# A change to a kernel

A Trainium2 kernel in raw Bass. Each change is traced through the code before it is run; then its result is given, and at the end why.

## The inputs

From the reference program:

~~~python
D_MODEL = 1024
BATCH = 1
SEQ = 1024
DEPTH = 1
DEC_BATCH = 8
DEC_SEQ = 4
PAST_LEN = 1024
PAGE_SIZE = 128
HEAD_DIM = 64
MIX_W = D_MODEL
N_HEADS = MIX_W // HEAD_DIM
H_FOX = N_HEADS // 2
H_NSA = N_HEADS - H_FOX
NSA_KV = 2
NSA_GH = H_NSA // NSA_KV
FOX_W = H_FOX * HEAD_DIM
NSA_W = H_NSA * HEAD_DIM
KV_W = NSA_KV * HEAD_DIM
CMP_LEN = 32
CMP_STRIDE = 16
CMP_HID = 4 * HEAD_DIM
SEL_LEN = 64
N_SELECT = 16
WINDOW = 512
Q_BLOCK = 128
N_BUCKETS = 32
MAX_DISTANCE = 128
D_FF = ((8 * D_MODEL // 3 + 127) // 128) * 128
CONV_W = 3
FORGET_BIAS = 4.0
IN_COLS = 3 * FOX_W + H_FOX + NSA_W + 6 * KV_W + 3 * H_NSA
EPS = 1e-6
NEG = -1e30
TINY = 1e-30
FORCE_SCORE = 1e4
SCALE = HEAD_DIM ** -0.5
kernel_name = 'hymba_fox_nsa_convffn_step'
_drawn_inputs = setup_inputs
def setup_inputs(seed: int = 0) -> dict:
    key = jax.random.key(seed)
    ks = jax.random.split(key, 24)
    n_pages = PAST_LEN // PAGE_SIZE
    n_used = DEC_BATCH * n_pages
    n_pool = n_used + max(1, n_used // 4)
    w_buf = min(WINDOW, PAST_LEN)
    def nrm(k, shape, s=1.0):
        return s * jax.random.normal(k, shape, jnp.float32)
    page_table = jax.random.permutation(ks[0], n_pool)[:n_used].reshape(DEC_BATCH, n_pages).astype(jnp.int32)
    return {
        'x_prompt': nrm(ks[1], (BATCH, SEQ, D_MODEL)),
        'x_sample': nrm(ks[2], (DEC_BATCH, DEC_SEQ, D_MODEL)),
        'cache_fox_kv': nrm(ks[3], (DEPTH, n_pool, PAGE_SIZE, 2, H_FOX, HEAD_DIM)),
        'cache_fox_logf': jax.nn.log_sigmoid(FORGET_BIAS + nrm(ks[4], (DEPTH, n_pool, PAGE_SIZE, H_FOX))),
        'cache_nsa_kv': nrm(ks[5], (DEPTH, n_pool, PAGE_SIZE, 4, NSA_KV, HEAD_DIM)),
        'state_win_kv': nrm(ks[6], (DEPTH, DEC_BATCH, w_buf, 2, NSA_KV, HEAD_DIM)),
        'state_conv': nrm(ks[7], (DEPTH, DEC_BATCH, CONV_W - 1, D_FF)),
        'page_table': page_table,
        'norm1_g': 1.0 + nrm(ks[8], (DEPTH, D_MODEL), 0.05),
        'w_in': nrm(ks[9], (DEPTH, D_MODEL, IN_COLS), D_MODEL ** -0.5),
        'b_forget': FORGET_BIAS + nrm(ks[10], (DEPTH, H_FOX), 0.1),
        'cmp_pos': nrm(ks[11], (DEPTH, 2, CMP_LEN, HEAD_DIM), 0.1),
        'cmp_w1': nrm(ks[12], (DEPTH, 2, CMP_LEN * HEAD_DIM, CMP_HID), (CMP_LEN * HEAD_DIM) ** -0.5),
        'cmp_b1': nrm(ks[13], (DEPTH, 2, CMP_HID), 0.01),
        'cmp_w2': nrm(ks[14], (DEPTH, 2, CMP_HID, HEAD_DIM), CMP_HID ** -0.5),
        'out_norm_g': 1.0 + nrm(ks[15], (DEPTH, MIX_W), 0.05),
        'w_out': nrm(ks[16], (DEPTH, MIX_W, D_MODEL), MIX_W ** -0.5),
        'norm2_g': 1.0 + nrm(ks[17], (DEPTH, D_MODEL), 0.05),
        'w_gu': nrm(ks[18], (DEPTH, D_MODEL, 2 * D_FF), D_MODEL ** -0.5),
        'conv_w': nrm(ks[19], (DEPTH, CONV_W, D_FF), CONV_W ** -0.5),
        'conv_b': nrm(ks[20], (DEPTH, D_FF), 0.01),
        'w_down': nrm(ks[21], (DEPTH, D_FF, D_MODEL), D_FF ** -0.5),
        'rel_bias': nrm(ks[22], (N_BUCKETS, H_NSA), 0.3),
        'final_norm_g': 1.0 + nrm(ks[23], (D_MODEL,), 0.05),
    }
def setup_inputs(seed=0):
    import zlib
    import numpy as np
    out = dict(_drawn_inputs(seed))
    spreads = {}
    factors = {'cmp_b1': 6.128, 'conv_b': 8.0}
    for name, (base, spread) in spreads.items():
        noise = np.random.default_rng([zlib.crc32(name.encode()), seed]).standard_normal(out[name].shape)
        drawn = base * np.exp(spread * noise) if base else spread * noise
        out[name] = jnp.asarray(drawn.astype(out[name].dtype))
    for name, factor in factors.items():
        out[name] = (out[name] * factor).astype(out[name].dtype)
    return out
~~~

## The kernel

This version passes the check below. Parts that the changes do not touch are left out, as marked.

~~~python
import math
from contextlib import ExitStack
import numpy as np
import concourse.bass as bass
from concourse import mybir
F32 = mybir.dt.float32
BF16 = mybir.dt.bfloat16
FR = mybir.dt.float32r
I32 = mybir.dt.int32
ALU = mybir.AluOpType
ACT = mybir.ActivationFunctionType
AX = mybir.AxisListType.X
ds = bass.ds
P = 128
D = 1024
T = 1024
NB, NQ = 8, 4
NS = NB * NQ
# ... lines 19 to 21 left out
HD = 64
H = 8
G = 2
GH = H // G
# ... lines 26 to 28 left out
NC = T // NSTR - 1
NSEL = T // HD + 1
WIN = 512
NBK = 32
FF = 2816
NF = FF // P
EPS = 1e-6
NEG = -1e30
C_QF, C_KF, C_VF, C_F, C_QN, C_NSA, C_WIN, C_GATE, C_END = 0, 512, 1024, 1536, 1544, 2056, 2568, 2824, 2848
# ... lines 38 to 44 stand in the diff
    def __init__(self, eng, sem):
        self.eng, self.sem, self.done, self.at = eng, sem, 0, 0
    def enter(self, i, per):
        self.at, self.k, self.per = self.done + i * per, 0, per
# ... lines 49 to 51 left out
        self.at, self.k = self.done, 0
# ... lines 53 to 72 left out
    def sb(self, name, shape, dt=F32):
        return self.stack.enter_context(self.nc.sbuf_tensor(name, shape, dt))
# ... lines 75 to 78 left out
    def sem(self, name):
        self.sems.append(self.nc.alloc_semaphore(name))
        return self.sems[-1]
    def block(self):
        return self.stack.enter_context(self.nc.Block())
def split(ph, name, shape):
    return ph.sb(f"{name}_hi", shape, FR), ph.sb(f"{name}_lo", shape, FR)
# ... lines 86 to 91 left out
def front(c):
# ... lines 93 to 95 left out
    seqs = lambda b: first_seq[b + 1] - first_seq[b]
    turn_of = lambda q: next((b, 1, q - first_seq[b], 1) for b in range(NBAT) if first_seq[b] <= q < first_seq[b + 1])
    steps = [(b, k, a) for b in range(NBAT) for k in range(2) for a in range(2)]
    turns = [(b, k, s, half) for b in range(NBAT) for k in range(2) for s in range(seqs(b)) for half in range(2)]
    number = {t: n for n, t in enumerate(turns)}
    during = {m: [] for m in range(-1, len(steps))}
    for b in range(NBAT):
        for k in range(2):
            mine = [t for t in turns if t[0:2] == (b, k)]
            m = 4 * b + 2 * k - 2
            if m < 0:
                during[-1] += mine
            else:
                during[m] += mine[:SB]
                during[m + 1] += mine[SB:]
    last_of = lambda b, k: number[b, k, seqs(b) - 1, 1] + 1
    with Phase(nc) as ph:
        ro = ph.sb("ro_rows", [H, 383])
        oh = ph.sb("oh_prompt", [NBK + 1, 383])
        rel = ph.sb("rel_diff", [NBK, NBK + 1])
        one_last = ph.sb("one_last", [NBK + 1, 1])
# ... lines 117 to 133 stand in the diff
        hs = ph.sb("cmp_hidden", [P, 4, SB * G * 64])
        NPOOL = d["cache_fox_logf"].shape[1]
        lpool = ph.sb("logf_pool", [NPOOL, P, H])
# ... lines 137 to 140 left out
        tr = [ph.ps(f"cmp_tr{i}", [P, 512]) for i in range(2)]
        hid = [ph.ps(f"cmp_hid{i}", [P, 512]) for i in range(2)]
        out = ph.ps("cmp_out", [P, 2, 512])
# ... lines 144 to 149 stand in the diff
        s_id = ph.sem("fills")
        s_pe = ph.sem("table_products")
        s_v = ph.sem("table_copies")
# ... lines 153 to 156 left out
        s_small = ph.sem("cmp_small_loaded")
        s_lf = ph.sem("logf_pool_loaded")
        s_pid = ph.sem("page_ids_wide_loaded")
        s_pos = ph.sem("cmp_pos_loaded")
        s_tl = ph.sem("wide_tables_loaded")
# ... lines 162 to 165 left out
        s_wd = ph.sem("cmp_w1_split")
        s_px = ph.sem("pos_turned")
        s_pad = ph.sem("cmp_pads_zeroed")
        s_ph = ph.sem("pos_rounded")
        s_ps = ph.sem("pos_split")
# ... lines 171 to 180 stand in the diff
        s_kv = ph.sem("cmp_out_copied")
        s_lt = ph.sem("logf_pages_transposed")
        s_cum = ph.sem("sample_cum")
        block = ph.block()
        w1_d = d["cmp_w1"][0]
        def load_rows(eng, which, q, part):
# ... lines 187 to 191 left out
            for i in range(4):
                p = 4 * part + i
                side = slice((p % 2) * 64, (p % 2) * 64 + 64)
                src = d["cache_nsa_kv"][0, ds(pages[i], 1)].rearrange("a (n r) w g e -> (a n) r (w g) e", r=2)
                for r in range(2):
                    eng.dma_start(rows[q % SB][side, p // 2, :, r, :], src[:, r, 0:4, :]).then_inc(s_rows[part][q % SB], 16)
        def load_w1(eng, n):
            k, half = n // 2, n % 2
            if n >= 2:
                eng.wait_ge(s_wd, n - 1)
            eng.dma_start(raw[n % 2][:, :, :], w1_d[k].rearrange("(j p) n -> p j n", p=P)[:, 8 * half:8 * half + 8, :]).then_inc(s_raw[n % 2], 16)
        @block.sync
        def _(sp):
# ... lines 205 to 208 left out
            sp.wait_ge(s_pt, 48)
            for q in range(seqs(0)):
                load_rows(sp, mybir.EngineType.SP, q, 0)
# ... lines 212 to 229 stand in the diff
            sp.wait_ge(s_v, 6)
            sp.dma_start(d["rep_d"], ro[:, :].rearrange("h (a n) -> h a n", a=1).to_broadcast([H, P, 383])).then_inc(s_st, 16)
            sp.dma_start(c.misc[:, :], d["c_misc"]).then_inc(s_ms, 16)
            sp.dma_start(c.smisc[:, :], d["c_smisc"]).then_inc(s_ms, 16)
            sp.wait_ge(s_st, 16)
            for h in range(H):
# ... lines 236 to 242 stand in the diff
            sp.dma_start(c.wr[0][:, :, :], d["w_in"][0].rearrange("(k p) n -> p k n", p=P)[:, :, C_VF:C_VF + 512]).then_inc(c.s_wr[0], 16)
            sp.wait_ge(s_hid, FIRST_DONE)
# ... lines 245 to 250 left out
        def _(pool):
            pool.memset(c.ident[:, :], 0.0).then_inc(s_id, 1)
            pool.memset(rbx[:, :, :, :, :], 0.0).then_inc(s_id, 1)
            pool.wait_ge(s_id, 2)
            pool.affine_select(out=c.ident[:, :], in_=c.ident[:, :], compare_op=ALU.not_equal, fill=1.0, base=0,
                               pattern=[[-1, P]], channel_multiplier=1).then_inc(s_id, 1)
            pool.memset(c.one[:, :], 1.0).then_inc(s_id, 1)
# ... lines 258 to 279 left out
        def _(pe):
            def turn(t):
                b, k, s, half = t
                n = number[t]
                q = first_seq[b] + s
                if k == 0 and half == 0:
                    pe.wait_ge(s_rows[0][q % SB], 128 * (q // SB + 1))
                    pe.wait_ge(s_rows[1][q % SB], 128 * (q // SB + 1))
                if n >= 2:
                    pe.wait_ge(s_lo, n - 1)
                for g in range(G):
                    for a in range(2):
                        at = g * 256 + a * P
                        part = rows[q % SB][:, 2 * half + a, 2 * k + g, :, :].rearrange("p r e -> p (r e)")
                        ins = pe.transpose(tr[n % 2][:, at:at + P], part, c.ident[:, :])
# ... lines 295 to 304 stand in the diff
                    pe.wait_ge(s_g, m - 1)
                for j in range(16):
                    if b == 0 and a == 0 and j == 0:
# ... lines 308 to 316 stand in the diff
                    ins = pe.matmul(dst, wt[1], x[0], start=False, stop=(j == 15))
                    if j % 4 == 1 and between:
                        turn(between.pop(0))
# ... lines 320 to 347 stand in the diff
                if b == 1:
                    pe.wait_ge(s_cum, 1)
                for g in range(G):
                    for a in range(2):
                        rhs = hs[:, a, 0:S * G * 64].rearrange("p (s g n) -> p s g n", s=S, g=G)[:, :, g, :]
                        pe.matmul(out[g * HD:(g + 1) * HD, 0, 0:S * 64].rearrange("p (s n) -> p s n", s=S), w2[:, 0, a, :], rhs,
                                  start=(a == 0), stop=(a == 1))
                for s in range(S):
                    for g in range(G):
                        for a in range(2):
                            at = (s * G + g) * 64
                            ins = pe.matmul(out[0:64, 1, at:at + HD], hs[:, 2 + a, at:at + 64], w2[:, 1, a, :],
                                            start=(a == 0), stop=(a == 1))
                ins.then_inc(s_o, 1)
            def tables():
                pe.wait_ge(s_ld, 16 * 4)
# ... lines 364 to 377 stand in the diff
            def gathered():
                pe.wait_ge(s_lf, 16)
                pe.wait_ge(s_oh, 2)
                pe.wait_ge(s_v, 6)
                for h in range(H):
# ... lines 383 to 401 stand in the diff
                    pe.wait_ge(s_lc, 1)
                    pe.wait_ge(s_kv, 1)
                    for p in range(PAGES):
                        ins = pe.transpose(out[0:NB * H, p // 4, (p % 4) * P:(p % 4 + 1) * P], lf[:, p, :], c.ident[:, :])
# ... lines 406 to 412 left out
        def _(act):
            def round_w1(n):
                k, half = n // 2, n % 2
                act.wait_ge(s_raw[n % 2], 16 * (n // 2 + 1))
                act.activation(w1[0][:, k, 8 * half:8 * half + 8, :], raw[n % 2][:, :, :], ACT.Copy).then_inc(s_wh, 1)
            def round_rows(t):
                b, k, s, half = t
                n = number[t]
                if b:
                    act.wait_ge(s_hid, 4 * (b - 1) + 2 * k + 2)
                act.wait_ge(s_tr, n + 1)
                act.activation(kept(xt[k][0], s, half), turned(n), ACT.Copy).then_inc(s_hi, 1)
            def gelu(m):
# ... lines 426 to 451 stand in the diff
                    round_rows(t)
                gelu(m)
# ... lines 454 to 459 left out
        def _(dve):
            def rest_w1(n):
                k, half = n // 2, n % 2
                at = np.s_[:, k, 8 * half:8 * half + 8, :]
                dve.wait_ge(s_wh, n + 1)
                dve.tensor_tensor(w1[1][at], raw[n % 2][:, :, :], w1[0][at], ALU.subtract).then_inc(s_wd, 1)
            def rest_rows(t):
                b, k, s, half = t
# ... lines 468 to 473 stand in the diff
                dve.tensor_copy(c.kc[:, first_seq[b]:first_seq[b] + S, :], out[:, 0, 0:S * 64].rearrange("p (s n) -> p s n", s=S))
                dve.tensor_copy(c.vc[:, first_seq[b]:first_seq[b] + S, :], out[0:64, 1, 0:S * P].rearrange("p (s n) -> p s n", s=S)).then_inc(s_kv, 1)
            dve.wait_ge(s_id, 5)
            for k in range(2):
                for t in xt[k]:
                    for s in range(SB):
                        ins = dve.tensor_copy(t[:, s, :, :, 64:CP], c.zero[:, :].to_broadcast([P, G * 8 * (CP - 64)])
# ... lines 481 to 513 stand in the diff
            dve.tensor_scalar(pidf[:, :], pidf[:, :], pno[0:NPOOL, 0:1], None, ALU.is_equal).then_inc(s_oh, 1)
            for m in range(2, len(steps)):
# ... lines 516 to 521 stand in the diff
                    dve.wait_ge(s_lg, 1)
                    dve.tensor_copy(lf[:, :, :].rearrange("n p (b h) -> n p b h", b=NB),
                                    ps_row[:, :].rearrange("n (h b p) -> n p b h", h=H, b=NB)).then_inc(s_lc, 1)
                if m == 6:
                    dve.wait_ge(s_lt, 1)
                    dve.tensor_tensor_scan(c.cum[0:64, 0:T], c.one[0:64, :].to_broadcast([64, T]),
# ... lines 528 to 535 left out
def far_end(c):
    nc = c.nc
    at = nc.sbuf_top
    def place(name, shape, dt=F32):
        nonlocal at
        at -= 4 * math.prod(shape[1:])
        return nc.alloc_sbuf_tensor_at(name, shape, dt, offset=at)
    c.wr = [place(f"w_rows{i}", [P, KD, 512]) for i in range(2)]
    end = at
    c.ws1 = tuple(place(f"w_rows_split1_{n}", [P, KD, 512], FR) for n in ("hi", "lo"))
    at = end
# ... lines 547 to 577 left out
def project(c):
# ... lines 579 to 593 left out
    steps = [(ci, t) for ci in range(4) for t in range(NR)] + [(ci, x) for ci in (4, 5) for x in range(12)]
# ... lines 595 to 619 left out
    with Phase(nc) as ph:
        ph.far("w_rows_split1_place", [P, 2, KD, 512])
        c.at_kr = nc.sbuf_base
        ws = [split(ph, "w_rows_split0", [P, KD, 512]), c.ws1]
        c.kr = [nc.alloc_sbuf_tensor_at(f"fox_k_pages{i}", [P, QB, 2, 512], F32, offset=c.at_kr + i * 4 * QB * 2 * 512) for i in range(2)]
# ... lines 625 to 659 left out
        def split_store(eng, n, name, sems):
            j, a, m = third(ksteps[n])
            at = np.s_[j * P:(j + 1) * P, a * CH:a * CH + m]
# ... lines 663 to 666 left out
        def _(sp):
            sp.dma_start(w[1][:, :, :], w_in[:, :, C_KF:C_KF + 512]).then_inc(s_w[1], 16)
            for t in range(4, NR):
                sp.wait_ge(s_xn, t - 3)
                src = d["x_prompt"][0, t * P:(t + 1) * P, :] if t < NT else d["x_sample"].rearrange("b q n -> (b q) n")
                sp.dma_start(x[t % 4][0:ROWS[t], :], src).then_inc(c.s_x1[t % 4], 16)
# ... lines 673 to 705 left out
        def _(pe):
            def turn_x(t):
# ... lines 708 to 711 left out
                for k in range(KD):
                    ins = pe.transpose(ntp[t % 2][:, k, 0:rows], xn[t % 2][0:rows, k * P:(k + 1) * P], c.ident[0:rows, 0:rows])
                ins.then_inc(s_nt, 1)
            def transposes(n):
# ... lines 716 to 722 left out
                for j in range(nb):
                    ins = pe.transpose(tp[n % 2][:, j, 0:rows], z[s % 3][0:rows, c0 + j * P:c0 + (j + 1) * P],
                                       c.ident[0:rows, 0:rows])
                ins.then_inc(s_tr, 1)
            def product(s):
# ... lines 728 to 732 left out
                for k in range(KD):
                    if t == 0 and k % KP == 0:
                        pe.wait_ge(s_lo, PIECES * ci + k // KP + 1)
                    if rowwise[s]:
                        rows = ROWS[t]
                        ins = split_products(pe, acc[s % 2][0:rows, 0:width(ci)], c.hT, ws[ci % 2], np.s_[:, k, t * P:t * P + rows],
# ... lines 739 to 760 left out
        def _(act):
            def copy(t):
                act.wait_ge(s_nt, t + 1)
                act.activation(c.hT[0][:, :, t * P:t * P + ROWS[t]], ntp[t % 2][:, :, 0:ROWS[t]], ACT.Copy).then_inc(s_nh, 1)
            def rounded(ci, pieces):
# ... lines 766 to 768 left out
                for k in pieces:
                    at = np.s_[:, k * KP:(k + 1) * KP, 0:width(ci)]
                    act.activation(ws[ci % 2][0][at], w[ci % 2][at], ACT.Copy).then_inc(s_hi, 1)
            def evacuated(s):
# ... lines 773 to 786 left out
                if rowwise[s]:
                    rows = ROWS[t]
                    act.activation(z[s % 3][0:rows, 0:width(ci)], acc[s % 2][0:rows, 0:width(ci)], ACT.Copy).then_inc(s_z, 1)
# ... lines 790 to 799 left out
            for s, (ci, t) in enumerate(steps):
# ... lines 801 to 818 left out
                if s == FIRST_Q + 5:
                    act.wait_ge(s_la, 2)
                    act.activation(fl[:, :, 1, :], fl[:, :, 2, :], ACT.Ln, bias=1.0).then_inc(s_la, 1)
# ... lines 822 to 824 left out
        def _(dve):
# ... lines 826 to 829 left out
            def rest(t):
                dve.wait_ge(s_nh, t + 1)
                at = np.s_[:, :, t * P:t * P + ROWS[t]]
                dve.tensor_tensor(c.hT[1][at], ntp[t % 2][:, :, 0:ROWS[t]], c.hT[0][at], ALU.subtract).then_inc(s_nl, 1)
            def rests(ci, pieces):
                for k in pieces:
                    at = np.s_[:, k * KP:(k + 1) * KP, 0:width(ci)]
                    dve.wait_ge(s_hi, PIECES * ci + k + 1)
                    dve.tensor_tensor(ws[ci % 2][1][at], w[ci % 2][at], ws[ci % 2][0][at], ALU.subtract).then_inc(s_lo, 1)
            def hi_lo(n, hi, lo, src):
# ... lines 840 to 843 left out
                dve.tensor_copy(hi, src).then_inc(s_kh, 1)
                dve.wait_ge(s_kh, sum(kept(m) for m in range(n + 1)))
                dve.tensor_tensor(lo, src, hi, ALU.subtract).then_inc(s_kt, 1)
            def key_copies(n):
# ... lines 848 to 860 left out
                else:
                    dst = {"k_fox": c.kf_new[:, :, :], "nsa": c.ks_new[:, :, :], "win": c.kw_new[:, :, :]}[kind]
                    dve.tensor_copy(dst, tp[n % 2][:, 0:nb, 0:rows]).then_inc(s_kt, 1)
# ... lines 864 to 871 left out
            for s, (ci, t) in enumerate(steps):
# ... lines 873 to 897 left out
                if s == FIRST_Q + 6:
# ... lines 899 to 901 left out
                    dve.tensor_tensor(fl[:, :, 3, :], fl[:, :, 0, :], fl[:, :, 1, :], ALU.subtract).then_inc(s_lf, 1)
# ... lines 903 to 919 left out
        def _(pool):
            def key_store(n):
# ... lines 922 to 933 left out
                for w_ in range(2):
                    if kind == "k_fox":
                        dst = d["kf_d"][w_].rearrange("(j s) d n -> (s d) j n", s=2)[:, :, t * P:(t + 1) * P]
                        pool.dma_start(dst, kt[n % 2][w_][:, :, :]).then_inc(s_ks[n % 2], 16)
                    else:
                        dst = d["ks_d" if kind == "nsa" else "kw_d"][w_].rearrange("g d n -> (g d) n")[:, t * P:(t + 1) * P]
                        pool.dma_start(dst, kt[n % 2][w_][:, 0, :]).then_inc(s_ks[n % 2], 16)
            n = 0
            for s, (ci, t) in enumerate(steps):
# ... lines 943 to 947 left out
                if ci < 4 and (kind != "win" or t >= NT - WIN // P):
                    cols = 256 if kind == "win" else 512
                    pool.dma_start(out[kind](t, cols), z[s % 3][0:ROWS[t], 0:cols]).then_inc(s_o[s % 3], 16)
# ... lines 951 to 990 left out
    at = (4 * B + k) * 2 * QB
# ... lines 992 to 994 left out
def load_page(c, eng, page, rows, w, sem):
    src = c.d["cache_fox_kv"][0, ds(page, 1)].rearrange("a n w h e -> (a n) w (h e)")
    eng.dma_start(rows, src[:, w, :]).then_inc(sem, 16)
# ... lines 998 to 1002 left out
def sample_attention(c):
# ... lines 1004 to 1008 left out
    with Phase(nc) as ph:
        kr = c.kr
        vr = [t[:, :, :].rearrange("p (s g) n -> p s g n", s=QB) for t in c.wr]
        w1 = [t[:, :, :].rearrange("p a (b n) -> p (a b) n", b=2) for t in c.wr]
# ... lines 1013 to 1022 left out
        hs = ph.sb("cmp_hidden_p", [P, 4, G * NC])
# ... lines 1024 to 1027 left out
        prow = prs[:, 0:NT * 256].rearrange("p (t n) -> p t n", t=NT)
        prn = [ph.sb(f"probs_new{i}", [QR, QB, NQ]) for i in range(2)]
        pT = [ph.sb(f"probs_T{i}", [P, PAGES * QR]) for i in range(2)]
        xt = [t[:, :].rearrange("p (g f n) -> p g f n", g=G, f=8) for t in pT]
# ... lines 1032 to 1045 left out
        S = ph.ps("s_ps", [P, 3 * 512])
        C = ph.ps("c_ps", [P, 512])
        O = ph.ps("o_ps", [P, 512])
# ... lines 1049 to 1096 left out
        def _(sp):
# ... lines 1098 to 1109 left out
            sp.dma_start(prow[:, :, :], d["nsa_kv_p"][0, 0].rearrange("(t p) w g e -> p t (w g e)", p=P)[:, :, 0:256]).then_inc(s_pl, 16)
# ... lines 1111 to 1129 left out
            for half in range(2):
                cols = slice(half * T // 2, (half + 1) * T // 2)
                for g in range(G):
                    sp.dma_start(c.ca_q[g * HD:(g + 1) * HD, :, cols],
                                 d["qn_d"][g * GH:(g + 1) * GH, :, cols].rearrange("h e n -> e h n")).then_inc(c.s_cq[half], 16)
# ... lines 1135 to 1138 left out
        def _(pool):
# ... lines 1140 to 1150 left out
            def load_selected(B):
                for a in range(4):
                    v = pages_of(c, mybir.EngineType.Pool, B, a)
                    for s in range(QB):
                        for g in range(2):
                            src = d["cache_nsa_kv"][0, ds(v[s][g], 1)].rearrange("a n w g e -> (a n) (w g e)")
                            pool.dma_start(sel[:, s, 2 * a + g, :], src[:, 256:512]).then_inc(s_sl, 16)
# ... lines 1158 to 1174 left out
        def _(pe):
# ... lines 1176 to 1191 left out
            def prompt_hidden(k):
                copied(("p", k, 1))
                pe.wait_ge(c.s_w1[k], 16)
                for a in range(2):
                    m = 2 * k + a
                    dst = (O, C)[k][:, a * G * NC:(a + 1) * G * NC].rearrange("p (g n) -> p g n", g=G)
# ... lines 1198 to 1221 left out
            def fox_scores(B, k):
# ... lines 1223 to 1225 left out
                cols = slice(k * 256, (k + 1) * 256)
# ... lines 1227 to 1275 left out
            def turn(B, kind):
                x = event(B, kind)
                pe.wait_ge(s_ex, x + 1)
                for m in range(1 if kind == "w" else 2):
                    n = number[kind, B, m]
                    free(n)
                    for j in range(4):
                        p = 4 * m + j
                        ins = pe.transpose(tr[n % 2][:, j * P:(j + 1) * P], pr[x % 2][:, p * P:(p + 1) * P], c.ident[:, :])
                    ins.then_inc(s_tr, 1)
                pe.wait_ge(s_pn, x + 1)
                pe.transpose(C[0:QB * NQ, 320:320 + QR], prn[x % 2][:, :, :].rearrange("p s q -> p (s q)"), c.ident[:, :]).then_inc(s_tn, 1)
# ... lines 1288 to 1338 left out
            def cmp_turn(B):
                pe.wait_ge(s_cp, B + 1)
                pe.transpose(C[0:NC, 64:64 + QR], pc[:, :], c.ident[:, :]).then_inc(s_ct, 1)
# ... lines 1342 to 1415 left out
        def _(act):
            def copy(tags):
                for tag in tags:
                    n = number[tag]
                    if n % 2 == 1:
                        act.wait_ge(s_tr, n + 1)
                        act.activation(target(tag), tr[1][:, :].rearrange("p (j n) -> p j n", j=4), ACT.Copy).then_inc(s_ev[1], 1)
            def probs(B, kind):
# ... lines 1424 to 1426 left out
                act.activation(pr[x % 2][:, 0:n], S[:, 0:n], ACT.Exp, bias=nm[:, x:x + 1], accum_out=sm[:, x:x + 1]).then_inc(s_ex, 1)
# ... lines 1428 to 1435 left out
            for k in range(2):
                for m in (2 * k, 2 * k + 1):
                    act.wait_ge(s_pk, 2 * k + 2)
                    act.activation(hs[:, m, :], (O, C)[k][:, (m - 2 * k) * G * NC:(m - 2 * k + 1) * G * NC], ACT.Gelu_apprx_tanh, bias=c.b1[:, m:m + 1]).then_inc(s_pg, 1)
            for B in range(2):
                act.wait_ge(s_cm, B + 1)
                act.activation(pc[:, :], sc[:, :], ACT.Exp, bias=nm[:, 6 + B:7 + B], accum_out=sm[:, 6 + B:7 + B]).then_inc(s_ce, 1)
# ... lines 1443 to 1453 left out
        def _(dve):
# ... lines 1455 to 1492 left out
            def fox_max(B):
# ... lines 1494 to 1496 left out
                dve.tensor_reduce(nm[:, x:x + 1], S[:, 0:T + NQ], AX, ALU.max, negate=True).then_inc(s_mx, 1)
            def selected_max(B):
# ... lines 1499 to 1505 left out
                dve.tensor_reduce(nm[:, x:x + 1], S[:, 0:T + NQ], AX, ALU.max, negate=True).then_inc(s_mx, 1)
            def window_max(B):
# ... lines 1508 to 1512 left out
                dve.tensor_reduce(nm[:, x:x + 1], S[:, 0:WIN + NQ], AX, ALU.max, negate=True).then_inc(s_mx, 1)
# ... lines 1514 to 1568 left out
            for g in range(G):
                rows, cols = slice(g * HD, g * HD + NC), slice(g * HD, (g + 1) * HD)
# ... lines 1571 to 1596 left out
class AttentionInputs:
# ... lines 1598 to 1604 left out
        self.raw = {kind: [ph.nc.alloc_sbuf_tensor_at(f"pa_v_{kind}_raw{u}", [P, NT, 2, HD], F32, offset=at_v + (2 * n + u) * 2 * NT * HD * 4)
                           for u in range(2)] for n, kind in enumerate(kinds) if n}
# ... lines 1607 to 1616 left out
        self.bias = {kind: [ph.sb(f"pa_bias_{kind}{i}", [P, self.width[kind]]) for i in range(2)] for kind in kinds}
# ... lines 1618 to 1621 left out
        for w_ in range(2):
# ... lines 1623 to 1626 left out
        for w_ in range(2):
# ... lines 1628 to 1630 left out
    def load_fox_bias(self, sp, d, h, u):
        sp.dma_start(self.bias["fox"][u][:, :], d["nc_d"][ds(h, 1), :].to_broadcast([P, T])).then_inc(self.s_fb[u], 16)
# ... lines 1633 to 1636 left out
    def load_first(self, sp, d, u):
# ... lines 1638 to 1640 left out
        for n, kind in enumerate(("sel", "win")):
            src = d["nsa_kv_p"][0, 0, :, 3, u, :] if kind == "sel" else d["vw_d"][:, u * HD:(u + 1) * HD]
# ... lines 1643 to 1646 left out
        for kind, src in (("sel", "ks_d"), ("win", "kw_d")):
# ... lines 1648 to 1656 left out
def compressed_attention(c, pa):
    nc, d = c.nc, c.d
    with Phase(nc) as ph:
# ... lines 1660 to 1668 left out
        S = [ph.ps(f"ca_s{i}", [P, GH, P]) for i in range(2)]
        T_ = [ph.ps(f"ca_t{i}", [P, GH, P]) for i in range(2)]
        O = [ph.ps(f"ca_o{i}", [P, GH, 256]) for i in range(2)]
# ... lines 1672 to 1696 left out
        def _(pe):
# ... lines 1698 to 1705 left out
            def turn(t):
                pe.wait_ge(s_e, t + 1)
                if t >= 2:
                    pe.wait_ge(s_c, t - 1)
                for m in range(GH):
                    ins = pe.transpose(T_[t % 2][:, m, :], sc[t % 2][:, G * m:G * m + G, :].rearrange("p g n -> p (g n)"), c.ident[:, :])
                ins.then_inc(s_t, 1)
# ... lines 1713 to 1774 left out
def prompt_attention(c, pa):
# ... lines 1776 to 1815 left out
    with Phase(nc) as ph:
        q, k, v = pa.q, pa.k, pa.v
        oj = [ph.sb(f"pa_job_out{i}", [P, NT, HD]) for i in range(2)]
        width, bias, s_fb, s_nb = pa.width, pa.bias, pa.s_fb, pa.s_nb
# ... lines 1820 to 1827 left out
        S = [ph.ps(f"pa_s{i}", [P, T]) for i in range(2)]
        PT = [c.tp[:, i, :] for i in range(2)]
        O = [ph.ps(f"pa_o{i}", [P, 512]) for i in range(2)]
# ... lines 1831 to 1900 left out
        def _(pool):
# ... lines 1902 to 1913 left out
            def turn(i, last, first=False):
                for j, (u, kind) in enumerate(jobs):
                    if last and j == NJ - 1:
                        break
                    h = i + GH * u
                    pool.wait_ge(s_mg, 6 * i + j + 2)
                    pool.wait_ge(s_co, 6 * i + j + 1)
                    settled(pool, c)
                    coef = co[:, j * NT:(j + 1) * NT].rearrange("p (t a) -> p t a", a=1).to_broadcast([P, NT, HD])
                    if kind == "fox":
                        pool.tensor_tensor(c.o[:, :, ds(h * HD, HD)], oj[j % 2][:, :, :], coef, ALU.mult).then_inc(s_mg, 1)
                    else:
                        dst = c.o[:, :, ds(h * HD + D // 2, HD)]
                        pool.tensor_tensor(oj[j % 2][:, :, :], oj[j % 2][:, :, :], coef, ALU.mult).then_inc(s_mc, 1)
                        pool.wait_ge(s_mc, 4 * i + (2 * u + (kind == "win")) + 2)
                        settled(pool, c)
                        pool.tensor_tensor(dst, dst, oj[j % 2][:, :, :], ALU.add).then_inc(s_mg, 1)
                    if last:
                        continue
                    if first and j == 0:
                        split_group(1)
                        pool.wait_ge(pa.s_fv[1], 16)
                        pa.split_values(pool, v["fox"][1], pa.v_raw[1], pa.s_vs[1], 6)
                    if kind == "fox":
                        fox_free(pool, i, u)
                        pa.load_fox(pool, d, h + 1, u)
                    if kind == "sel":
                        pool.wait_ge(pa.s_fv[u], 16 * i + 32)
                        settled(pool, c)
                        pa.split_values(pool, v["fox"][u], pa.v_raw[u], pa.s_vs[u], 2 * i + u + 7)
                    if kind == "win":
                        nsa_free(pool, i, u)
                        pa.load_nsa(pool, d, h + 1, u)
# ... lines 1947 to 1950 left out
            for n in range(PJ - 1):
                rows = oj[1][:, 2 * n:2 * n + 2, :]
                coef = co[:, (NJ - 1) * NT + 2 * n:(NJ - 1) * NT + 2 * n + 2].rearrange("p (t a) -> p t a", a=1).to_broadcast([P, 2, HD])
                dst = c.o[:, 2 * n:2 * n + 2, D - HD:D]
# ... lines 1955 to 1959 left out
        def _(pe):
# ... lines 1961 to 1988 left out
            def turn(n):
                s, a, m = chunks[n]
                if n == of_unit[s][0]:
                    pe.wait_ge(s_e, s + 1)
                if n in freed_by:
                    pe.wait_ge(s_cd, freed_by[n] + 1)
                for x, (key, slot) in enumerate(slots(s)[a:a + m]):
                    at = (key - first_tile(s)) * P
                    ins = pe.transpose(bank(n)[:, x * P:(x + 1) * P], sc[s % 3][:, at:at + P], c.ident[:, :])
                ins.then_inc(s_t, 1)
# ... lines 1999 to 2086 left out
        def _(dve):
# ... lines 2088 to 2132 left out
            def last_pair(p, s, t, j):
# ... lines 2134 to 2151 left out
                dst = c.o[:, t - 1:t + 1, D - HD:D]
# ... lines 2153 to 2182 left out
def output_and_norm(c, oT, wo, gate):
# ... lines 2184 to 2186 left out
    with Phase(nc) as ph:
        raw, x, g1, g2 = c.op_raw, c.op_x, c.op_g1, c.op_g2
# ... lines 2189 to 2203 left out
        s_wd = ph.sem("w_out_rest_dve")
# ... lines 2205 to 2210 left out
        s_pe = ph.sem("op_products")
# ... lines 2212 to 2221 left out
        def _(sp):
# ... lines 2223 to 2227 left out
            for t, rows in enumerate(ROWS):
# ... lines 2229 to 2232 left out
                src = d["x_prompt"][0, t * P:(t + 1) * P, :] if t < NT else d["x_sample"].rearrange("b q n -> (b q) n")
# ... lines 2234 to 2448 left out
class DownAhead:
    def __init__(self, nc, at, s_first):
        HW, HT = D // 2, T // 2
# ... lines 2452 to 2462 left out
def gate_up(c, hT, act_T, gate, ahead):
    nc, d = c.nc, c.d
    SG = NQ + 2
    with Phase(nc) as ph:
        w, ws, s_w, s_hi, s_lo = gate.w, gate.ws, gate.s_w, gate.s_hi, gate.s_lo
        at = gate.end
# ... lines 2469 to 2490 left out
        s_ld = ph.sem("conv_tables_loaded")
        s_et = ph.sem("hist_turned")
        s_ec = ph.sem("hist_copied")
        s_g = ph.sem("gate_products")
# ... lines 2495 to 2507 left out
        s_ph = ph.sem("down_rounded_ahead")
# ... lines 2509 to 2527 left out
        def _(pe):
            def tables():
                pe.wait_ge(s_ld, 48)
                pe.transpose(E_[0][:, 0, 0:4 * NF], cw_rows[0:4 * NF, :], c.ident[0:4 * NF, 0:4 * NF]).then_inc(s_et, 1)
                for f in range(NF):
                    if f % 4 == 0:
                        pe.wait_ge(s_ec, f // 4 if f else 1)
                    ins = pe.transpose(E_[(f // 4 + 1) % 2][:, f % 4, 0:2 * NB], rows_io[0:2 * NB, f * P:(f + 1) * P],
                                       c.ident[0:2 * NB, 0:2 * NB])
                    if f % 4 == 3 or f == NF - 1:
                        ins.then_inc(s_et, 1)
# ... lines 2539 to 2712 left out
def down(c, act_T, ahead):
    nc, d = c.nc, c.d
    HW, HT, HF = D // 2, T // 2, NF // 2
    NPAIR = HT // P
# ... lines 2717 to 2719 left out
    RB = 3
    W_POOL = [len(b) > 1 for a, b, o in PRODUCTS]
    A_DVE = [len(a) > 1 for a, b, o in PRODUCTS]
    steps = [(p, k) for p in range(NPD) for k in range(HF)]
    chunk_of = {k: n for n, (a, m) in enumerate(CHUNKS) for k in range(a, a + m)}
    with Phase(nc) as ph:
        raw = [ph.sb(f"w_down_raw{i}", [P, 2, 2, HW]) for i in range(RB)]
# ... lines 2727 to 2739 left out
        s_g = ph.sem("final_gain_loaded")
# ... lines 2741 to 2744 left out
        s_pe = ph.sem("down_products")
# ... lines 2746 to 2805 left out
        def _(sp):
# ... lines 2807 to 2827 left out
            for n, t in enumerate(T2_TILES):
                sp.wait_ge(s_y, n + 1)
                dst = d["y_p"][0, t * P:(t + 1) * P, :] if t < NT else d["y_s"].rearrange("b q n -> (b q) n")
# ... lines 2831 to 3031 left out
    rel = np.zeros((NBK, NBK + 1), np.float32)
    rel[np.arange(NBK), np.arange(NBK)] = 1
# ... lines 3034 to 3065 left out
    at = 0
# ... lines 3067 to 3070 left out
    at = 0
# ... lines 3072 to 3080 left out
        c.ident = top.sb("ident", [P, P])
        c.ident16 = top.sb("ident16", [P, P], BF16)
        c.causal16 = top.sb("causal16", [P, P], BF16)
        c.one = top.sb("one", [P, 1])
# ... lines 3085 to 3193 left out
~~~

## The check

Each version is built for the chip and then run in the instruction-level simulator with its race detector on. The run must end, and the outputs must be finite and agree with the reference within bounds. A version can fail by a data race, a semaphore race, a deadlock, NaN or inf, wrong values, a read of memory that it has not written, or a refusal by the build. The simulator fills memory that was never written with NaN and refuses most reads of bytes that still belong to an earlier tile.

## Change 1, to the kernel above

~~~diff
--- before.py
+++ after.py
@@ -38,7 +38,7 @@
 ROWS = [P] * NT + [NS]
 CH = TT // 3
 SB = 3
-CP = 66
+CP = 68
 QB = 4
 QR = QB * HQ
 class Chain:
@@ -117,17 +117,17 @@
         rb = ph.sb("rb", [NBK, H])
         rba = ph.sb("rba", [NBK + 1, H])
         rbx = ph.sb("rbx", [NBK + 1, NQ, QB, H, NQ])
+        at_w1 = nc.sbuf_base
         w1 = split(ph, "cmp_w1_split", [P, 2, 16, 256])
+        at_k1 = at_w1 + 4 * 16 * 256
+        ohs = nc.alloc_sbuf_tensor_at("table_sample", [NBK + 1, NQ, 451], F32, offset=at_k1)
+        ohc = nc.alloc_sbuf_tensor_at("table_compressed", [NBK + 1, 16, P], F32, offset=at_k1 + 4 * 8 * 256)
         rows = [ph.far(f"cmp_rows{i}", [P, 4, 4, 2, HD]) for i in range(SB)]
         raw = [ph.far(f"cmp_w1_raw{i}", [P, 8, 256]) for i in range(2)]
         xt_first = [ph.far(f"cmp_rows_T0_{n}", [P, SB, G, 8, CP], FR) for n in ("hi", "lo")]
         w2 = c.w2
         pos = ph.sb("cmp_pos_sb", [2 * 16, P])
-        pos_s = ph.sb("cmp_pos_split", [P, 2, 16, 2], FR)
-        prow = ph.sb("cmp_bias_rows", [3, 512])
-        flat = [t[0:NBK + 1, :, :].rearrange("p a n -> p (a n)") for t in raw]
-        ohs = flat[0][:, 0:NQ * 451].rearrange("p (q n) -> p q n", q=NQ)
-        ohc = flat[1][:, :].rearrange("p (m n) -> p m n", m=16)
+        b1 = ph.sb("cmp_b1_columns", [P, 4])
         xt = [tuple(xt_first), split(ph, "cmp_rows_T1", [P, SB, G, 8, CP])]
         norm = FirstNorm(c)
         FIRST_DONE = len(steps) - 2
@@ -144,6 +144,8 @@
         ps_row = ph.ps("ps_row", [P, 512])
         ps_s = ph.ps("ps_s", [P, 512])
         ps_r, ps_c = ps_row[:, 400:400 + H], out[:, 1, 0:16 * H].rearrange("p (m h) -> p m h", m=16)
+        ps_pos = out[:, 0, 0:32].rearrange("p (k h f) -> p k f h", k=2, h=2)
+        blocks = lambda b: 64 if b else 66
         s_pt = ph.sem("page_ids_loaded")
         s_ld = ph.sem("tables_loaded")
         s_ms = ph.sem("misc_loaded")
@@ -171,10 +173,7 @@
         s_tr = ph.sem("cmp_transposed")
         s_hi = ph.sem("cmp_rows_rounded")
         s_lo = ph.sem("cmp_rows_split")
-        s_pp = ph.sem("pos_products")
-        s_pr = ph.sem("pos_rows_copied")
-        s_bp = ph.sem("bias_products")
-        s_b1 = ph.sem("bias_copied")
+        s_b1 = ph.sem("bias_summed")
         s_hid = ph.sem("cmp_hidden_products")
         s_g = ph.sem("cmp_gelu")
         s_o = ph.sem("cmp_out_products")
@@ -212,18 +211,12 @@
             load_w1(sp, 2)
             load_w1(sp, 3)
             load_rows(sp, mybir.EngineType.SP, 2, 0)
-            sp.dma_start(pos[:, :], d["cmp_pos"][0].rearrange("k (j r) e -> (k j) (r e)", r=2)).then_inc(s_pos, 16)
+            for k in range(2):
+                sp.dma_start(b1[:, 2 * k:2 * k + 2], d["cmp_b1"][0, k].rearrange("(a p) -> p a", p=P)).then_inc(s_small, 16)
             sp.dma_start(w2[:, :, :, :], d["cmp_w2"][0].rearrange("k (a p) n -> p k a n", p=P)).then_inc(s_small, 16)
-            sp.dma_start(prow[2:3, :], d["cmp_b1"][0].rearrange("k n -> (k n)").rearrange("(a n) -> a n", a=1)).then_inc(s_small, 16)
-            for dst, src in ((rel[:, :], d["c_rel"]), (one_last[:, :], d["c_one"]), (rb[:, :], d["rel_bias"]), (oh[:, :], d["c_oh"])):
-                sp.dma_start(dst, src).then_inc(s_ld, 16)
             sp.dma_start(pid[:, :], d["page_table"].rearrange("b p -> (b p)").rearrange("(a n) -> a n", a=1).to_broadcast([NPOOL, NB * PAGES]))\
                 .then_inc(s_pid, 16)
             sp.dma_start(pno[:, :], d["c_row"]).then_inc(s_pid, 16)
-            sp.wait_ge(s_wd, 3)
-            sp.dma_start(ohs, d["c_smp"]).then_inc(s_tl, 16)
-            sp.wait_ge(s_wd, 4)
-            sp.dma_start(ohc, d["c_cmp"]).then_inc(s_tl, 16)
             sp.dma_start(lpool[:, :, :], d["cache_fox_logf"][0]).then_inc(s_lf, 16)
             for q in range(3, 5):
                 load_rows(sp, mybir.EngineType.SP, q, 0)
@@ -236,7 +229,7 @@
                 sp.dma_start(d["tb_d"][h, :, :], bass.AP(d["rep_d"].tensor, h * P * 383 + 127, [[382, P], [1, 256]])).then_inc(s_tb, 16)
             for q in range(5, NB):
                 load_rows(sp, mybir.EngineType.SP, q, 0)
-            sp.wait_ge(s_pe, 4)
+            sp.wait_ge(s_wd, 4)
             for t in range(2):
                 sp.dma_start(c.n1_x[t][:, :], d["x_prompt"][0, t * P:(t + 1) * P, :]).then_inc(c.s_x1[t], 16)
             sp.wait_ge(s_tr, len(turns))
@@ -295,10 +288,12 @@
                 ins.then_inc(s_tr, 1)
             def products(m):
                 b, k, a = steps[m]
-                S = seqs(b)
+                S, N = seqs(b), blocks(b)
                 between = list(during[m])
                 if m == 0:
-                    pe.wait_ge(s_pad, 6)
+                    pe.wait_ge(s_pad, 5)
+                if b == 0 and a == 0:
+                    pe.wait_ge(s_ps, k + 1)
                 if a == 0:
                     pe.wait_ge(s_lo, last_of(b, k))
                 if m >= 2:
@@ -308,9 +303,9 @@
                         pe.wait_ge(s_wd, 2 * k + 1)
                     if b == 0 and a == 0 and j == 8:
                         pe.wait_ge(s_wd, 2 * k + 2)
-                    cols = np.s_[:, 0:S, :, j % 8, j // 8:j // 8 + 64]
+                    cols = np.s_[:, 0:S, :, j % 8, j // 8:j // 8 + N]
                     x = [t[cols].rearrange("p s g n -> p (s g) n") for t in xt[k]]
-                    dst = hid[m % 2][:, 0:S * G * 64].rearrange("p (x n) -> p x n", n=64)
+                    dst = hid[m % 2][:, 0:S * G * N].rearrange("p (x n) -> p x n", n=N)
                     wt = [t[:, k, j, a * P:(a + 1) * P] for t in w1]
                     pe.matmul(dst, wt[0], x[0], start=(j == 0), stop=False)
                     pe.matmul(dst, wt[0], x[1], start=False, stop=False)
@@ -320,28 +315,14 @@
                 ins.then_inc(s_hid, 1)
                 for t in between:
                     turn(t)
-            def positions():
-                pe.wait_ge(s_ps, 1)
-                pe.wait_ge(s_wd, 4)
-                for k in range(2):
-                    for j in range(16):
-                        for w_ in range(2):
-                            ins = pe.matmul(out[0:2, 0, k * 256:(k + 1) * 256], pos_s[:, k, j, :], w1[w_][:, k, j, :],
-                                            start=(j == 0 and w_ == 0), stop=(j == 15 and w_ == 1))
-                ins.then_inc(s_pp, 1)
             def turn_positions():
                 pe.wait_ge(s_pos, 16)
-                pe.transpose(ps_s[:, 0:32], pos[:, :], c.ident[0:32, 0:32]).then_inc(s_px, 1)
-            def bias():
-                pe.wait_ge(s_pr, 1)
-                for m in range(4):
-                    ins = pe.matmul(out[:, 1, m:m + 1], prow[:, m * P:(m + 1) * P], c.one[0:3, :], start=True, stop=True)
-                ins.then_inc(s_bp, 1)
+                pe.transpose(out[:, 0, 0:32], pos[:, :], c.ident[0:32, 0:32]).then_inc(s_px, 1)
             def outputs(b):
                 S = seqs(b)
                 pe.wait_ge(s_g, 4 * b + 4)
                 if b == 0:
-                    pe.wait_ge(s_small, 32)
+                    pe.wait_ge(s_small, 48)
                     pe.wait_ge(s_v, 8)
                 else:
                     pe.wait_ge(s_kv, b)
@@ -364,14 +345,14 @@
                 pe.matmul(ps_r[0:NBK + 1, :], rel[:, :], rb[:, :], start=True, stop=True).then_inc(s_pe, 1)
                 pe.wait_ge(s_v, 1)
                 pe.matmul(ps_row[0:H, 0:383], rba[:, :], oh[:, :], start=True, stop=True).then_inc(s_pe, 1)
-            def wide_tables():
+            def sample_table():
                 pe.wait_ge(s_tl, 32)
                 pe.wait_ge(s_v, 5)
                 for q in range(NQ):
                     ins = pe.matmul(ps_s[:, 0:451], rbx[:, q, :, :, :].rearrange("p s h q -> p (s h q)"), ohs[:, q, :],
                                     start=(q == 0), stop=(q == NQ - 1))
                 ins.then_inc(s_pe, 1)
-                pe.wait_ge(s_b1, 1)
+            def compressed_table():
                 for m in range(16):
                     ins = pe.matmul(ps_c[:, m, :], ohc[:, m, :], rba[:, :], start=True, stop=True)
                 ins.then_inc(s_pe, 1)
@@ -383,19 +364,18 @@
                     ins = pe.matmul(ps_row[:, h * 64:(h + 1) * 64], lpool[:, :, h], pidf[:, :], start=True, stop=True)
                 ins.then_inc(s_lg, 1)
             pe.wait_ge(s_id, 5)
-            for t in during[-1]:
+            turn_positions()
+            tables()
+            sample_table()
+            for t in during[-1][:2]:
+                turn(t)
+            compressed_table()
+            for t in during[-1][2:]:
                 turn(t)
             for m, (b, k, a) in enumerate(steps):
                 products(m)
                 if b and (k, a) == (0, 0):
                     outputs(b - 1)
-                if m == 0:
-                    turn_positions()
-                if m == 1:
-                    positions()
-                    tables()
-                    bias()
-                    wide_tables()
                 if m == 3:
                     gathered()
                 if m == 6:
@@ -426,26 +406,34 @@
                 b, k, a = steps[m]
                 if b and (k, a) == (0, 0):
                     act.wait_ge(s_o, b)
-                if m == 0:
-                    act.wait_ge(s_b1, 1)
+                if b == 0:
+                    act.wait_ge(s_b1, m + 1)
                 act.wait_ge(s_hid, m + 1)
-                n = seqs(b) * G * 64
-                act.activation(hs[:, 2 * k + a, 0:n], hid[m % 2][:, 0:n], ACT.Gelu_apprx_tanh, bias=c.b1[:, 2 * k + a:2 * k + a + 1]).then_inc(s_g, 1)
+                x, N = seqs(b) * G, blocks(b)
+                act.activation(hs[:, 2 * k + a, 0:x * 64].rearrange("p (x n) -> p x n", n=64),
+                               hid[m % 2][:, 0:x * N].rearrange("p (x n) -> p x n", n=N)[:, :, 0:64], ACT.Gelu_apprx_tanh, bias=c.b1[:, 2 * k + a:2 * k + a + 1]).then_inc(s_g, 1)
+            act.dma_start(pos[:, :], d["cmp_pos"][0].rearrange("k (j r) e -> (k j) (r e)", r=2)).then_inc(s_pos, 16)
+            for dst, src in ((rel[:, :], d["c_rel"]), (one_last[:, :], d["c_one"]), (rb[:, :], d["rel_bias"]), (oh[:, :], d["c_oh"])):
+                act.dma_start(dst, src).then_inc(s_ld, 16)
             act.wait_ge(s_pt, 48)
+            act.dma_start(ohs[:, :, :], d["c_smp"]).then_inc(s_tl, 16)
+            act.dma_start(ohc[:, :, :], d["c_cmp"]).then_inc(s_tl, 16)
             load_w1(act, 0)
             load_w1(act, 1)
-            act.wait_ge(s_pad, 6)
+            act.wait_ge(s_pad, 5)
+            act.wait_ge(s_px, 1)
+            for k in range(2):
+                act.activation(xt[k][0][:, 0, 0, :, 64:66], ps_pos[:, k, :, :], ACT.Copy).then_inc(s_ph, 1)
             round_w1(0)
             round_w1(1)
             for t in during[-1] + during[0]:
                 round_rows(t)
+            act.wait_ge(s_pe, 4)
             round_w1(2)
             round_w1(3)
-            act.wait_ge(s_px, 1)
-            act.activation(pos_s[:, :, :, 0], ps_s[:, 0:32].rearrange("p (k j) -> p k j", k=2), ACT.Copy).then_inc(s_ph, 1)
+            gelu(0)
             for t in during[1]:
                 round_rows(t)
-            gelu(0)
             gelu(1)
             for m in range(2, len(steps)):
                 for t in during[m]:
@@ -468,6 +456,13 @@
                 n = number[t]
                 dve.wait_ge(s_hi, n + 1)
                 dve.tensor_tensor(kept(xt[k][1], s, half), turned(n), kept(xt[k][0], s, half), ALU.subtract).then_inc(s_lo, 1)
+            def bias_sum(m):
+                b, k, a = steps[m]
+                at = 2 * k + a
+                if m == 0:
+                    dve.wait_ge(s_small, 48)
+                dve.wait_ge(s_hid, m + 1)
+                dve.tensor_tensor(c.b1[:, at:at + 1], hid[m % 2][:, 64:65], b1[:, at:at + 1], ALU.add).then_inc(s_b1, 1)
             def results(b):
                 S = seqs(b)
                 dve.wait_ge(s_o, b + 1)
@@ -481,33 +476,33 @@
                                               .rearrange("p (g f n) -> p g f n", g=G, f=8))
                     ins.then_inc(s_pad, 1)
             dve.memset(c.cum[64:P, :], 0.0).then_inc(s_pad, 1)
-            dve.memset(prow[0:2, :], 0.0).then_inc(s_pad, 1)
-            dve.wait_ge(s_pad, 6)
-            rest_w1(0)
-            rest_w1(1)
-            for t in during[-1] + during[0]:
-                rest_rows(t)
-            rest_w1(2)
-            rest_w1(3)
-            dve.wait_ge(s_ph, 1)
-            dve.tensor_tensor(pos_s[:, :, :, 1], ps_s[:, 0:32].rearrange("p (k j) -> p k j", k=2), pos_s[:, :, :, 0], ALU.subtract).then_inc(s_ps, 1)
-            for t in during[1]:
-                rest_rows(t)
-            dve.wait_ge(s_pp, 1)
-            dve.tensor_copy(prow[0:2, :], out[0:2, 0, :]).then_inc(s_pr, 1)
+            dve.wait_ge(s_pad, 5)
+            for k in range(2):
+                dve.wait_ge(s_ph, 2)
+                dve.tensor_tensor(xt[k][1][:, 0, 0, :, 64:66], ps_pos[:, k, :, :], xt[k][0][:, 0, 0, :, 64:66], ALU.subtract).then_inc(s_ps, 1)
             dve.wait_ge(s_pe, 1)
             dve.tensor_scalar(rba[:, :], ps_r[0:NBK + 1, :], one_last[:, 0:1], None, ALU.add).then_inc(s_v, 1)
             dve.wait_ge(s_v, 1)
             for q in range(NQ):
                 dve.tensor_copy(rbx[:, q, :, :, q], rba[:, :].rearrange("p (s h) -> p s h", s=1).to_broadcast([NBK + 1, QB, H])).then_inc(s_v, 1)
-            dve.wait_ge(s_bp, 1)
-            dve.tensor_copy(c.b1[:, :], out[:, 1, 0:4]).then_inc(s_b1, 1)
             dve.wait_ge(s_pe, 2)
             dve.tensor_copy(ro[:, :], ps_row[0:H, 0:383]).then_inc(s_v, 1)
+            rest_w1(0)
             dve.wait_ge(s_pe, 3)
             dve.tensor_copy(c.bias_s[:, :], ps_s[:, 0:451]).then_inc(s_v, 1)
+            rest_w1(1)
+            for t in during[-1][:2]:
+                rest_rows(t)
             dve.wait_ge(s_pe, 4)
             dve.tensor_copy(c.cb[:, :, 47:63], ps_c[:, :, :].rearrange("p m h -> p h m")).then_inc(s_v, 1)
+            for t in during[-1][2:] + during[0]:
+                rest_rows(t)
+            rest_w1(2)
+            rest_w1(3)
+            bias_sum(0)
+            for t in during[1]:
+                rest_rows(t)
+            bias_sum(1)
             dve.wait_ge(s_pid, 32)
             dve.tensor_copy(pidf[:, :], pid[:, :]).then_inc(s_oh, 1)
             dve.wait_ge(s_oh, 1)
@@ -516,6 +511,8 @@
                 b, k, a = steps[m]
                 for t in during[m]:
                     rest_rows(t)
+                if b == 0:
+                    bias_sum(m)
                 if b and (k, a) == (0, 0):
                     results(b - 1)
                 if m == 4:
~~~

### Trace

1. The hunks in order.
 - `CP` goes 66 to 68: the `xt` tiles grow and pad columns are 64..67.
 - `ohs`, `ohc` move from the `raw` buffers to fixed addresses inside `w1[0]`, k=1 half; `pos_s`, `prow` go; `b1` [P,4] arrives.
 - `ps_pos` is a view of `out` bank 0; `blocks(b)` is 66 for b=0, else 64.
 - Semaphores `s_pp`, `s_pr`, `s_bp` go; `s_b1` becomes a count.
 - SP: loads of pos, tables, `ohs`, `ohc` go; two `b1` loads arrive on `s_small`; the `n1_x` wait becomes `s_wd` 4.
 - PE: `products` uses N columns and waits `s_ps`; `positions`, `bias` go; tables run first.
 - ACT: loads, position rounding, `s_pe` 4 before `round_w1(2)`, gelu on strided views.
 - DVE: pads, position rest, tables, `bias_sum`.

2. Space for the tables in `w1`. `w1[0]` is [P,2,16,256], 4·8192 = 32768 bytes per partition. `at_k1 = at_w1 + 16384`, the k=1 half. `ohs` takes 4·451·4 = 7216 bytes, and `ohc` begins 8192 later with 16·128·4 = 8192 bytes. Both fit exactly in k=1: `ohs` in j 0..7, `ohc` in j 8..15. Whether `sbuf_base` is already aligned where `w1` lands is not printed; tensor sizes before it are multiples of 4 (rbx 4·4·8·4·4=2048 bytes, rba 32, rel 132, one_last 4). If the allocator rounds a start up, say to 32 bytes, does `ohc` spill? The end could fall short by the pad at the low side: `ohs` would then begin up to 28 bytes earlier, inside the end of the k=0 half. Its first bytes would overlap `w1[0][:,0,15,...]`. `round_w1(1)` writes that half early, in a possible race with `sample_table`. The printed code uses the same device elsewhere: `c.at_kr = nc.sbuf_base` taken directly before `split`. The alignment rule is not printed, so this stays an unsettled risk.

3. The writers of `w1[0]` k=1 against the table reads. `round_w1(2)` writes k=1, j 0..7. ACT waits `s_pe` 4 first. `s_pe` increments: `ps_r` product, `ps_row` product, `sample_table`, `compressed_table`, hence 4 at the end of the last table read. Both loads finish before `s_tl` 32, which `sample_table` awaits; `compressed_table` follows on PE. Closed. `w1[1]` begins 32768 later and is untouched.

4. Position path. ACT queues the load of `pos` with `s_pos` 16, and PE's `turn_positions` waits 16 and writes `out[:,0,0:32]`, from [32,128] to [128,32]. ACT waits `s_px` 1 and writes `xt[k][0][:,0,0,:,64:66]`. Row index is k·16+j, and `"p (k h f) -> p k f h"` with h=2, f=8 makes j = h·8+f, column 64+h. For j the product slice is `j % 8, j // 8 : j//8 + 66`, so output column 64 reads tile column 64 + j//8 at f = j%8: exactly pos j. Column 65 reads up to 66, a zero pad, within 68. Only g=0, s=0 carries it, and `hid[...,64:65]` is x=0, column 64. The row order inside P, (r e) with r=2, matches `w1_d[k] "(j p) n"`: p = r·64+e. The sum over j is Σ pos·w1, the bias wanted. The products cover hi·hi, hi·lo, lo·hi.

5. Do the pads get overwritten, or do turned rows touch 64? `kept` is not printed; rows turn 64 blocks per sequence and the former pad began at 64 as well. For the normal sequence blocks, output n≤63 reads column j//8+n ≤ 64. Column 64 formerly held zero, and now for s=0,g=0 it holds pos. Does it corrupt output n=63? Column 63 of the product would be block 63, and 1024/16 − 1 = 63 valid blocks are 0..62. Block 63 is therefore spurious: in the old code it used the pad, now at slices j≥8 it uses pos, finite. `c.cb[:, :, 47:63]` and `NC = T // NSTR - 1` = 63 suggest the 64th is ignored, and it was junk-valued before too (a half window). kc and vc at 63 stay finite. Closed as far as the print goes.

6. Batch 1 and later. For b≥1, N=64, and `xt` s=0 still holds pos at 64: same spurious block only. PE strides: `"p s g n -> p (s g) n"` on [P,S,G,8,CP] has s step G·8·CP = g step·2, so merging is legal. PSUM width: S·G·N = 3·2·66 = 396 ≤ 512 for b=0, one bank. Later 384 if S=3.

7. Gate for the position write. ACT waits `s_pad` 5: pads are 4 tiles plus one `cum` memset, total 5 with the `prow` memset gone. The former 6 matches. DVE waits `s_ph` 2, then writes `xt[k][1]` with `s_ps`. PE waits `s_ps` ≥ k+1 at b=0,a=0; one DVE queue, increments in order. Hi is written before `s_ph` 2, so it is covered. DVE reading `xt[0][0]` from ACT is under `s_ph`. Are FR outputs from PSUM legal? The passing code did the like for `pos_s`.

8. PSUM `out` bank 0 readers against later writers. `ps_pos` is in bank 0, read by ACT and DVE. Can both read at once? ACT reads k=0 and k=1, and DVE's wait is 2, so it begins after both. Bank 0's next writer is `outputs(0)`, after `s_g` 4, and transitively after `s_ps`. `compressed_table` writes bank 1 (`out[:,1,0:128]`), read by DVE at `s_pe` 4 and finished by `s_v` 8, awaited in `outputs(0)`.

9. `ps_row` is shared by `ps_r` at 400..408 and `ps_row[0:H,0:383]`, one bank. The second product waits `s_v` 1, after the DVE read of `ps_r`. `gathered` waits `s_v` 6. Order of `s_v`: 1 for rba, 5 after four rbx copies, 6 ro, 7 bias_s, 8 cb: DVE order unchanged.
 `sample_table` waits 5 before reading `rbx`; the pool memset is under `s_id` 5.

10. Deadlock check on DVE against PE and ACT. DVE: pads, `s_ph`, then `s_pe` 1 and 2, `rest_w1(0)` (needs `s_wh` 1), `s_pe` 3, `rest_w1(1)`, two `rest_rows`, `s_pe` 4. PE: positions, tables, sample, two turns (n=0,1, no `s_lo` wait), compressed, turns n≥2 waiting `s_lo` n−1. ACT: `round_w1(0)`, `round_w1(1)`, `round_rows` in order, then `s_pe` 4. PE's turn 0 needs only rows and `s_tr`. PE reaches compressed without `s_lo`. No cycle there. `load_w1(2)` on SP waits `s_wd` 1, `load_w1(3)` waits 2: DVE reaches both after `s_pe` 3, and `sample_table` needs `s_tl`, loaded by ACT before `load_w1`. SP ahead of that loads rows 0 and 1; apart from the page table (`s_pt`), PE needs no SP item until rows. The SP wait on `s_v` 6 comes before `s_pe` 4 and holds nothing back.

11. ACT–DVE–PE over the first steps. PE `products(0)` includes turns of `during[0]` between; `round_rows` for `during[0]` precedes `round_w1(2)`. `products(1)` waits for `during[1]` turns only inside itself; ACT runs `gelu(0)` before `during[1]` rows. `gelu(0)` needs `s_b1` 1, from `bias_sum(0)`, which needs `s_hid` 1, at the end of `products(0)`'s matmuls. `products(0)` j=8 needs `s_wd` 2, given earlier. The turns in `during[0]` need `s_lo` of earlier turns. DVE does `rest_rows` of `during[0]` and then `rest_w1(2)`, `(3)`, then `bias_sum(0)`: ACT's `round_w1(3)` precedes gelu(0), with no cyclic need. For m=2: DVE `rest_rows(during[2])` then `bias_sum(2)`; ACT does rows, then `gelu(2)`; PE `products(2)` needs `s_g` 1 and `s_wd` 3, 4. `during[2]` turns lie in `products(2)`, and rows for b=1 wait `s_hid` 2 for k=0; `during[m=2]` is 4+0−2 = 2. Fine. `products(3)` waits `s_g` 2. Closed.

12. Bank conflict on `hid[m%2]`. DVE `bias_sum(m)` reads it, then ACT's gelu waits `s_b1` m+1. PE's next write, in `products(m+2)`, waits `s_g` m+1. Ordered. `c.b1` columns: at = 2k+a = m; c.b1 is reused across b=1, and gelu(m≥4) runs later on the same ACT queue after `s_b1` 4. `s_small` total: 16·2 + 16 = 48, one wait value, full sum. The `b1` DMA has a 4-byte innermost run, slow but legal.

13. The `n1_x` load formerly waited `s_pe` 4, since its place held the tables in `raw`. Now `s_wd` 4 shows that `raw` is fully read; the reader list in printed lines is round and rest only. SP cannot stall: `s_wd` 4 is reached by DVE independent of SP's later work, except SP's `rows` q 3.. load earlier. Rows q≥3 wait on turns in left-out lines, progressing through PE.

14. Forecast: the riskiest new access is the table in the `w1` k=1 half, closed by `act.wait_ge(s_pe, 4)`; the remaining doubts are the address from `sbuf_base` and unseen lines. No printed fault survives, so a pass is the likelier result.

Verdict before the run: it passes the check (chance of passing: 77 in 100).

### Result

The version passed the check. It also gave the right result on a Trainium2 chip.

## Why change 1 passed

A near version failed with a data race:

~~~text
PsumBankConflict: PSUM bank conflict (core 0): DVE READ(cmp_out) and the earlier Activation READ(cmp_out) both use PSUM bank 4, partitions 0-31, and nothing orders them: the earlier instruction is Activation instruction #11 and engine DVE is only synchronized with Activation instructions through #10.
Prior Instruction I-2266 : ACT Activation out=[dt.float32r@cmp_rows_T1_hi_set+64:[[3264, 128], [68, 8], [1, 2]]] in=[dt.float32@cmp_out_set+16:[[1024, 128], [1, 8], [8, 2]], 0, 1, 0] func=ActivationFunctionType.Copy  update:S[pos_rounded]++1
[cut]
~~~

From that version to this one:

~~~diff
--- before.py
+++ after.py
@@ -479,5 +479,5 @@
             dve.wait_ge(s_pad, 5)
             for k in range(2):
-                dve.wait_ge(s_ph, k + 1)
+                dve.wait_ge(s_ph, 2)
                 dve.tensor_tensor(xt[k][1][:, 0, 0, :, 64:66], ps_pos[:, k, :, :], xt[k][0][:, 0, 0, :, 64:66], ALU.subtract).then_inc(s_ps, 1)
             dve.wait_ge(s_pe, 1)
~~~

The place that the near version broke is `ps_pos`, a view of `out` bank 0 that two engines read. `turn_positions` writes it once; Activation rounds it twice, `ps_pos[:, k, :, :]` for k=0 and k=1, each `.then_inc(s_ph, 1)`; then DVE reads the same bank in its two subtractions.

The near version had `dve.wait_ge(s_ph, k + 1)`. At k=0 DVE waited only for the first rounding, so its read of `cmp_out` could run beside Activation's second read. The message names that pair: a DVE READ and the earlier Activation READ of `cmp_out`, PSUM bank 4, with DVE ordered only through Activation #10. The prior instruction writes `cmp_rows_T1_hi` and reads at offset +16, which is the k=1 rounding.

Both only read, but nothing orders them here; they collide because they share the bank. The Trainium skill's PSUM page says that two engines on one bank and quadrant at once collide, reads against reads included. With `dve.wait_ge(s_ph, 2)` both roundings are complete before DVE's first read. The later writer of bank 0, `outputs(0)`, follows `s_g` 4, which lies behind `products` that waited `s_ps`.

The trace in hindsight. Step 8 decided it: it asked whether both engines could read bank 0 at once and closed that with DVE's wait of 2, the very line that differs from the near version.

Step 2 left open whether `ohs` might begin below the k=1 half; this build and run met no such overlap. Steps 5 and 13 rested partly on left-out lines (`kept`, other users of the `raw` space).

Step 10 is false in "DVE reaches both after `s_pe` 3": `rest_w1(0)`, which gives `s_wd` 1, stands before DVE's wait for `s_pe` 3, and only `rest_w1(1)` stands after it; there is still no cycle. It is also wrong that turn 0 needs `s_tr`: `turn` increments `s_tr` and does not wait on it.

Step 6 takes S=3 for b=0. SP loads `range(seqs(0))` and then sequence 2 on its own, which implies S=2 and 264 columns; the bound of 512 holds either way.

Step 14 ranks the table in the `w1` k=1 half as the riskiest new access. No run shown here tests that ranking; the access that the near run shows to break is the shared read of `ps_pos`, closed by `dve.wait_ge(s_ph, 2)`.

To carry over. When a change lets a second engine read a PSUM bank that another engine reads in several instructions, check that the wait covers the last of those reads, not just the one that produces the needed operand.
